# A change to a kernel

A Trainium2 kernel in raw Bass. Each change is traced through the code before it is run; then its result is given, and at the end why.

## The inputs

From the reference program:

~~~python
D_MODEL = 1024
BATCH = 1
SEQ = 512
DEPTH = 1
HEAD_DIM = 128
N_HEADS = D_MODEL // HEAD_DIM
GDN_HEADS = N_HEADS // 2
NSA_HEADS = N_HEADS - GDN_HEADS
GDN_WIDTH = GDN_HEADS * HEAD_DIM
NSA_WIDTH = NSA_HEADS * HEAD_DIM
GDN_CONV = 4
GDN_CHUNK = 64
CMP_BLOCK = 32
CMP_STRIDE = 16
SEL_BLOCK = 64
N_SELECT = 16
WINDOW = 512
Q_BLOCK = 128
D_FF = 2816
FFN_CONV = 3
N_GATES = 3
IN_SPLITS = (GDN_WIDTH, GDN_WIDTH, GDN_WIDTH, GDN_WIDTH, GDN_HEADS, GDN_HEADS,
             NSA_WIDTH, HEAD_DIM, HEAD_DIM, HEAD_DIM, HEAD_DIM, HEAD_DIM, HEAD_DIM,
             N_GATES * NSA_HEADS)
N_IN = 4 * GDN_WIDTH + 2 * GDN_HEADS + NSA_WIDTH + 6 * HEAD_DIM + N_GATES * NSA_HEADS
EPS = 1e-6
NEG_INF = -1e30
FORCE_BONUS = 1e4
CHUNK = 64
N_META = 16
META_PAD = (CHUNK - N_META % CHUNK) % CHUNK
RMS_EPS = 1e-6
GLA_HEADS = 4
GLA_DK = D_MODEL // 8
GLA_DV = D_MODEL // 4
GLA_GATE_RANK = 16
GLA_GATE_NORM = 16.0
GLA_QK = GLA_HEADS * GLA_DK
GLA_VW = GLA_HEADS * GLA_DV
def setup_inputs(seed=0):
    out = dict(first_inputs(seed))
    for name, value in second_inputs(seed + 1).items():
        if name != "x":
            out[name + "_2"] = value
    return out
def setup_inputs(seed=0):
    import zlib
    import numpy as np
    out = dict(_drawn_inputs(seed))
    spreads = {}
    factors = {'norm1_w': 4.274,
     'gdn_out_norm_w': 5.154,
     'nsa_q_norm_w': 8.0,
     'nsa_k_norm_cmp': 29.367,
     'nsa_k_norm_slc': 8.0,
     'nsa_k_norm_win': 8.0,
     'cmp_k_pos': 8.0,
     'cmp_v_pos': 61.259,
     'norm2_w': 3.692,
     'ffn_conv_b': 3.82,
     'gla_b_gate_2': 2.83,
     'gla_norm_w_2': 98.561,
     'ssd_d_2': 200.0,
     'ssd_norm_w_2': 182.304,
     'ln_final_w_2': 22.825,
     'ln_mix_w_2': 3.583,
     'ssd_conv_b_2': 32.753,
     'ln_ffn_w_2': 64.0}
    for name, (base, spread) in spreads.items():
        noise = np.random.default_rng([zlib.crc32(name.encode()), seed]).standard_normal(out[name].shape)
        drawn = base * np.exp(spread * noise) if base else spread * noise
        out[name] = __import__('jax').numpy.asarray(drawn.astype(out[name].dtype))
    for name, factor in factors.items():
        out[name] = (out[name] * factor).astype(out[name].dtype)
    return out
~~~

## The kernel

This version passes the check below. Parts that the changes do not touch are left out, as marked.

~~~python
import concourse.bass as bass
from concourse import mybir
from contextlib import ExitStack
F32 = mybir.dt.float32
R32 = mybir.dt.float32r
U32 = mybir.dt.uint32
ALU = mybir.AluOpType
ACT = mybir.ActivationFunctionType
AX = mybir.AxisListType
M, A_, S_ = ALU.mult, ALU.add, ALU.subtract
NEG = -1e30
EPS = 1e-6
class Mark:
    def __init__(self, name, sem, base):
        self.name, self.sem, self.base = name, sem, base
# ... lines 16 to 18 left out
    def wait_ge(self, mark, v):
        v += mark.base
        if v > self.met.get(mark.sem.name, 0):
            self.e.wait_ge(mark.sem, v)
            self.met[mark.sem.name] = v
    def then_inc(self, ins, mark):
        ins.then_inc(mark.sem, 1)
        self.sent[mark.name] = self.sent.get(mark.name, 0) + 1
        self.end = (mark, self.sent[mark.name])
    def settle(self):
        self.wait_ge(*self.end)
CHAINS = [
# ... lines 31 to 39 stand in the diff
    [("at_pv", 16), ("go_mm2", 8), ("ss_mm", 32)],
    [("g3_mm", 26), ("gsq_mm", 4), ("cb_mm", 4)],
    [("gall", 4), ("sg_mm", 16)],
    [("scv", 1), ("st_sq", 40)],
# ... lines 44 to 50 stand in the diff
    [("u_sr", 5), ("g1_sc", 5), ("go_hi", 4), ("gk_x", 4), ("pj_t", 16)],
    [("w1a", 10), ("g0_ex", 1), ("g2_sc", 5), ("go_c", 8), ("pj_tM", 4)],
# ... lines 53 to 66 stand in the diff
    [("dc_v", 3), ("g1_dv", 21), ("gk_c", 4), ("xd", 32)],
    [("g2_dv", 21), ("gkd", 4), ("yi", 16)],
# ... lines 69 to 87 left out
def weave(*gens):
    gens = [[g, n, 0.0] for g, n in gens]
    while gens:
        for x in list(gens):
            x[2] += x[1]
            while x[2] >= 1:
                x[2] -= 1
                if next(x[0], 0) == 0:
                    gens.remove(x)
                    break
                yield
def together(*gens):
    for _ in weave(*gens):
# ... lines 101 to 108 left out
def ts(e, out, a, s1, op0, s2=None, op1=None):
    if op1 is None:
        return e.tensor_scalar(out, a, s1, None, op0)
    return e.tensor_scalar(out, a, s1, s2, op0, op1)
def stt(e, out, a, x, b, op0, op1):
    return e.scalar_tensor_tensor(out=out, in0=a, scalar=x, in1=b, op0=op0, op1=op1)
def bc(ap, n):
    a = ap.unsqueeze(2)
    return a.to_broadcast([a.shape[0], a.shape[1], n])
def rep(ap, n):
    a = ap.unsqueeze(1)
# ... lines 120 to 124 left out
CONST = {}
GT = 128
ND = 512 - GT
# ... lines 128 to 164 left out
def _plan():
# ... lines 166 to 189 left out
    want("ada", 12, 24, 2048, False)
# ... lines 191 to 212 left out
def _build(nc, D, ctx):
    s = Sems(nc, ctx)
    def sb(name, shape, dt=F32, c=ctx):
        return c.enter_context(nc.sbuf_tensor(name, shape, dt))
    cst = sb("cst", [128, D["consts"].shape[1]])
    C = {k: cst[:, o:o + n] for k, (o, n) in CONST.items()}
# ... lines 219 to 239 left out
    ident = C["ident"]
    pm = bank[7]
    xd_ = nc.dram_tensor("x_spill", (128, 8, 512), F32).ap()
    gs_ = nc.dram_tensor("gate_spill", (128, 4, 512), F32).ap()
    yd_ = nc.dram_tensor("y_spill", (128, 8, 512), F32).ap()
    gg_ = nc.dram_tensor("gla_gates", (128, 16, 512), F32).ap()
# ... lines 246 to 252 stand in the diff
                sb(f"nr_{i}", [128, 4], F32, c))
    nb = {}
# ... lines 255 to 295 left out
    with ExitStack() as ar:
        x1 = sb("x1", [128, 8, 512], F32, ar)
        nb[1] = norm_bufs(1, ar)
        nb[2] = nb[1]
# ... lines 300 to 305 stand in the diff
        with ExitStack() as am:
            vt = sb("vt", [128, 4, 1024], F32, am)
# ... lines 308 to 311 left out
            msk = sb("msk", [128, 1024], U32, am)
# ... lines 313 to 322 left out
        with ExitStack() as a2:
            oh = sb("oh", [128, 8, 512], R32, a2)
            ol = sb("ol", [128, 8, 512], R32, a2)
# ... lines 326 to 376 left out
    gsel = sb("gsel", [128, 2, 128], U32)
    with ExitStack() as ar:
        s_ = sb("s_", [128, 16, 128], F32, ar)
        sr = sb("sr", [128, 256], F32, ar)
        top = sb("top", [128, 16, 16], F32, ar)
        tix = sb("tix", [128, 16, 16], U32, ar)
        sel = sb("sel", [128, 3, 128], F32, ar)
        red8 = sb("red8", [128, 2, 8], F32, ar)
        tops = [top, cols[:, 0:256].rearrange("p (n k) -> p n k", n=16), top, top]
        tixs = [tix, cst[:, 256:512].bitcast(U32).rearrange("p (n k) -> p n k", n=16), tix, tix]
        Ah = [sb(f"Ah{j}", [128, 4, 128], F32, ar) for j in range(2)]
        Bh = [sb(f"Bh{j}", [128, 4, 128], F32, ar) for j in range(2)]
        ub = [sb(f"ub{j}", [128, 1024], F32, ar) for j in range(2)]
# ... lines 390 to 395 stand in the diff
    best, pix, pa = by_h8(spare[:, 5, :]), by_h8(spare[:, 6, :].bitcast(U32)), by_h8(spare[:, 7, :].bitcast(U32))
    hT = hhu[:, :, 16:16 + GT]
# ... lines 398 to 404 stand in the diff
        pl = [sb(f"pl{j}", [128, 2, ND], R32, ar) for j in range(2)]
        with ExitStack() as a2:
# ... lines 407 to 410 left out
        fin = sb("fin", [128, 8, 512], F32, ar)
# ... lines 412 to 414 left out
    SLOT = {(n, i): k for k, (n, i, _, _) in enumerate(plan)}
# ... lines 416 to 464 left out
    def end_sc(a):
        a.then_inc(a.e.activation(dots[:, 0:1], C["ones"][:, 0:1], ACT.Copy), s("sc_end"))
    def end_ve(v):
        v.then_inc(v.e.memset(dots[:, 1:2], 0.0), s("ve_end"))
    def arrive(line, k):
        line.wait_ge(s("sc_end"), k)
        line.wait_ge(s("ve_end"), k)
# ... lines 472 to 495 left out
    def dense(p, name, n0, n1, per, kt, rhs, ready, place, free, sem, v0, s0=0):
# ... lines 497 to 518 left out
        for _ in g:
# ... lines 520 to 559 left out
    def norm_table(a):
        a.then_inc(a.e.activation(dots[:, 0:1], C["ones"][:, 0:1], ACT.Sqrt), s("sc"))
# ... lines 562 to 573 left out
    def norm_roots(a, i, src):
# ... lines 575 to 579 left out
        a.then_inc(a.e.activation(dots[:, 0:1], C["ones"][:, 0:1], ACT.Sqrt), s("sc"))
# ... lines 581 to 591 left out
    def norm_mean(v, i):
        nr = nb[i][2]
        v.wait_ge(s("st_mm"), 8 + i)
        v.then_inc(ts(v.e, nr[:, :], sum_bank(i)[:, 0:4], 1.0 / 1024, M, EPS, A_), s("ve"))
        v.settle()
        v.then_inc(v.e.reciprocal(nr[:, :], nr[:, :]), s("st_rc"))
    def norm_ve(v, i, src, wcol, shift=None, out=None):
# ... lines 599 to 608 left out
        for k in range(8):
            if out is not None:
                v.then_inc(stt(v.e, out[:, k, :], src[:, k, :], wcol[:, k:k + 1], bank[6][:, :], M, M), s("fin"))
# ... lines 612 to 614 left out
            v.then_inc(stt(v.e, nq[k % 3][:, :], src[:, k, :], wcol[:, k:k + 1], bank[6][:, :], M, M), s("nq"))
# ... lines 616 to 623 left out
    def ada_ve(v, i, k0, k1):
        v.wait_ge(s("scv"), 1)
        v.wait_ge(s(f"ring{SLOT['ada', i] % 4}"), 16 * (SLOT["ada", i] // 4 + 1))
        if i >= 19 and k0 == 0:
            v.wait_ge(s("ada"), ada_at[i - 3])
# ... lines 629 to 637 left out
    def ada_pe(p, i):
# ... lines 639 to 642 left out
        p.then_inc(ins, s("ada"))
# ... lines 644 to 661 left out
    def first_sc(a):
        a.e.dma_start(cols[:, :], D["cols"]).then_inc(s("cols").sem, 16)
        a.e.dma_start(cst[:, :], D["consts"]).then_inc(s("consts").sem, 16)
# ... lines 665 to 674 left out
    def first_ve(v):
# ... lines 676 to 681 left out
        v.wait_ge(s("ada"), 6)
# ... lines 683 to 686 left out
        v.then_inc(stt(v.e, scl[:, 0:8], modc[:, 8:16], 1.0, cc["norm1"], A_, M), s("mods"))
# ... lines 688 to 736 left out
    def units_root(a, x):
        r, c, _ = units_at(x)
        a.wait_ge(s("u_rc"), x + 1)
        a.then_inc(a.e.activation(ur[r, c], ur[r, c], ACT.Sqrt), s("u_sr"))
    def units_mean(v, x):
# ... lines 742 to 745 left out
        v.then_inc(ts(v.e, ur[r, c], bank[7][r, c], f, M, EPS, A_), s("ve"))
        v.settle()
        v.then_inc(v.e.reciprocal(ur[r, c], ur[r, c]), s("u_rc"))
    def units_scale(v, x):
        for j in range(*UNITS[x]):
            src, _, fac = unit[j]
            v.wait_ge(s("u_all"), j + 1)
            v.then_inc(stt(v.e, src, src, fac, bank[4 + j % 3][:, 0:src.shape[1]], M, M), s("u_fin"))
# ... lines 754 to 772 left out
    def blocks_ve(v, c):
# ... lines 774 to 778 left out
        v.then_inc(v.e.tensor_tensor(blk[:, 0:16, :], src[:, :, 0:31], bc(pos[:, 0:16], 31), A_), s("ve"))
        v.then_inc(v.e.tensor_tensor(blk[:, 16:32, :], src[:, :, 1:32], bc(pos[:, 16:32], 31), A_), s("blk"))
# ... lines 781 to 784 left out
    def decay_pe(p):
# ... lines 786 to 788 left out
        p.then_inc(mm(p, bank[3][:, 0:16], [(C["upper"], g16)], check=False), s("dc_mm"))
        p.then_inc(mm(p, bank[3][:, 16:32], [(C["ones"], g16)], check=False), s("dc_mm"))
# ... lines 791 to 808 left out
    def decay_ve(v):
# ... lines 810 to 812 left out
        v.then_inc(ts(v.e, nA[:, :], nA[:, :], -1.0, M), s("ve"))
# ... lines 814 to 816 left out
        v.then_inc(stt(v.e, u, u, 0.0, sm["v"][:, :, :], ALU.max, A_), s("ve"))
# ... lines 818 to 1048 left out
        for _ in range(j):
# ... lines 1050 to 1079 left out
    def lane_sc(a, j):
# ... lines 1081 to 1086 left out
        for _ in range(j):
            yield
        for i, what in enumerate(LANE):
# ... lines 1090 to 1103 left out
            elif what == "X0":
                a.then_inc(a.e.activation(t["X"], ps, ACT.Copy), sc)
# ... lines 1106 to 1109 left out
    def lane_ve(v, j):
        t, dv = chunk(j), s(f"g{j}_dv")
        ps = quad(bank[j][:, :])
        tt = v.e.tensor_tensor
        AT, XT, Y, X = t["AT"][:, :, :], t["XT"][:, :, :], t["Y"][:, :, :], t["X"]
        for _ in range(j):
            yield
        for i, what in enumerate(LANE):
# ... lines 1118 to 1123 left out
            if what == "v":
                v.then_inc(tt(t["v"], ps, bc(sm["beta"][:, j, :], 128), M), dv)
            elif what == "beta":
                v.then_inc(tt(AT, ps, Y, M), dv)
                v.then_inc(tt(Y, Y, rep(C["upper"], 4), M), s("ve"))
# ... lines 1129 to 1131 left out
            elif what == "qk":
# ... lines 1133 to 1135 left out
                v.then_inc(tt(XT, AT, rep(C["lvl0"], 4), M), s("ve"))
                v.settle()
                v.then_inc(tt(XT, rep(ident, 4), XT, S_), s(f"g{j}_rd"))
            elif what[0] == "Y":
                v.then_inc(tt(Y, ps, rep(C["lvl" + what[1]], 4), M), dv)
            elif what[0:2] == "XT":
                v.then_inc(tt(XT, XT, ps, S_), dv)
            else:
                v.then_inc(tt(X, X, ps, S_), dv)
# ... lines 1145 to 1216 left out
    def chain_ve(v):
        tt = v.e.tensor_tensor
        for n, step in enumerate(CHAIN):
# ... lines 1220 to 1222 left out
            for mt in range(4):
# ... lines 1224 to 1239 left out
                if n == at:
                    r = gor[:, mt, :]
                    v.wait_ge(s("go_mm"), mt + 1)
                    v.then_inc(ts(v.e, r, bank[3][:, 0:4], 1 / 128, M, EPS, A_), s("ve"))
                    v.settle()
                    v.then_inc(v.e.reciprocal(r, r), s("go_rc"))
                if n == CHAIN_AT["all", mt]:
                    v.wait_ge(s("go_all"), mt + 1)
                    v.wait_ge(s("gzl"), 16)
                    v.then_inc(stt(v.e, t["out"], t["out"], cc["gdnn"], quad(bank[3][:, :]), M, M), s("ve"))
# ... lines 1250 to 1342 left out
    def attn_ve(v):
# ... lines 1344 to 1348 left out
        for n in range(51):
            if n < 48:
                ps, s4 = bank[4 + n % 2], st[:, n % 8, :]
                v.wait_ge(s("at_s"), n + 1)
                v.then_inc(v.e.tensor_reduce(s4[:, 0:1], ps[:, 0:span_of(n)], AX.X, ALU.max), s("ve"))
                v.settle()
                v.then_inc(ts(v.e, s4[:, 1:2], s4[:, 0:1], -1e25, ALU.max, -SCL, M), s("at_mx"))
            if 1 <= n < 49:
# ... lines 1357 to 1360 left out
                v.then_inc(ts(v.e, s4[:, 3:4], s4[:, 2:3], 1e-30, ALU.max, gates[:, mt, 3 * h + br:3 * h + br + 1], M),
# ... lines 1362 to 1386 left out
    def mixer_ve(v):
# ... lines 1388 to 1391 left out
        v.wait_ge(s("ada"), ada_at[23])
        v.then_inc(v.e.tensor_tensor(modc[:, 16:48], pm[:, 16:48], cc["adab"][:, 16:48], A_), s("ve"))
        v.settle()
        v.then_inc(stt(v.e, scl[:, 8:16], modc[:, 32:40], 1.0, cc["norm2"], A_, M), s("ve"))
# ... lines 1396 to 1468 left out
    def res_ve(v, z, n, gate, sem):
        v.wait_ge(s("ff"), z + 1)
        v.then_inc(stt(v.e, x1[:, n, :], bank[z % 6][:, :], modc[:, gate + n:gate + n + 1], x1[:, n, :], M, A_), sem)
    def ffn_ve(v):
        arrive(v, 3)
# ... lines 1474 to 1482 left out
        for half in range(2):
            for n in range(22):
# ... lines 1485 to 1489 left out
                v.then_inc(ts(v.e, c[:, :], ps[:, :], w[:, 2:3], M, w[:, 3:4], A_), s("ve"))
                v.settle()
                v.then_inc(stt(v.e, c[:, 1:512], ps[:, 0:511], w[:, 1:2], c[:, 1:512], M, A_), s("ve"))
                v.settle()
                v.then_inc(stt(v.e, c[:, 2:512], ps[:, 0:510], w[:, 0:1], c[:, 2:512], M, A_), s("fc"))
# ... lines 1495 to 1502 left out
            for n in range(8):
                res_ve(v, 8 + 30 * half + 22 + n, n, 40, s("rd"))
                if half:
                    norm_add(v, 2, n - 1)
                if half and n == 7:
# ... lines 1508 to 1513 stand in the diff
        for i in range(4):
            w = tiles(take(p, "qk2", i), 2, 8)
# ... lines 1516 to 1538 left out
        def decays():
            p.wait_ge(s("g2w"), 16)
            for h in range(4):
                p.wait_ge(*((s("glo"), 2) if h < 2 else (s("G"), h - 1)))
                p.then_inc(mm(p, bank[4 + h % 2][:, :], [(g2w[:, 128 * h:128 * h + 128], glo[:, 16:528])]), s("G_mm"))
# ... lines 1544 to 1546 left out
            p.then_inc(ins, s("G_mm"))
        for i in range(4):
# ... lines 1549 to 1563 left out
            p.then_inc(mm3(p, bank[6 + i % 2][:, 0:256], [(mk(k), w(k)) for k in range(8)]), s("vm_mm"))
            gone("v2", i, s("vm_mm"), i + 1)
    def gla_in_sc(a):
        arrive(a, 4)
# ... lines 1568 to 1589 left out
    def gla_in_ve(v):
# ... lines 1591 to 1597 left out
                v.then_inc(v.e.tensor_copy(km[:, n - 4, :], ps[:, 0:16]), s("ve"))
# ... lines 1599 to 1608 left out
        for h in range(4):
            v.wait_ge(s("G_mm"), h + 1)
            v.then_inc(ts(v.e, G[:, h, :], bank[4 + h % 2][:, :], cc["bgate"][:, h:h + 1], A_), s("G"))
        v.wait_ge(s("G_mm"), 5)
# ... lines 1613 to 1616 left out
        for i in range(4):
            v.wait_ge(s("vm_mm"), i + 1)
# ... lines 1619 to 1640 left out
    def logs_ve(v):
        parts = ((lt, flat(G[:, :, :])), (ltm, flat(Gm[:, :, :])))
        v.wait_ge(s("gln"), 2)
        for l, z in parts:
            v.then_inc(stt(v.e, l, z, 0.0, l, ALU.min, S_), s("ve"))
        v.settle()
        for l, z in parts:
            v.then_inc(ts(v.e, l, l, 1 / 16, M), s("ve"))
        v.settle()
        for h in range(4):
            v.then_inc(v.e.tensor_tensor_scan(G[:, h, :], C["notfirst"], lt[:, 512 * h:512 * h + 512], 0.0, M, A_),
# ... lines 1652 to 1657 left out
    def gprep_sc(a, h):
        a.wait_ge(s("gcum"), 1)
        if h:
            a.wait_ge(s("gkd_mm"), h)
# ... lines 1662 to 1671 left out
    def gprep_ve(v, h):
        tt = v.e.tensor_tensor
# ... lines 1674 to 1684 left out
        v.then_inc(tt(kn, kh, eN, M), s("gkn"))
        v.then_inc(v.e.tensor_copy(glg[h % 2][:, :].unsqueeze(2), by8(eG)[:, :, 63:64]), s("ve"))
# ... lines 1687 to 1690 left out
        v.then_inc(ts(v.e, kdm[:, :], Gm[:, h, :], Gm[:, h, 15:16], S_, -1.0, M), s("gk_d"))
# ... lines 1692 to 1700 left out
    def gscan_pe(p):
# ... lines 1702 to 1721 left out
        for h in range(5):
# ... lines 1723 to 1733 left out
            if here:
# ... lines 1735 to 1739 left out
                p.then_inc(ins, s("gkd_mm"))
# ... lines 1741 to 1748 left out
            if here:
                qe = E[f"qe{h % 2}"]
                p.wait_ge(s("gkn"), h + 1)
# ... lines 1752 to 1821 left out
    def gscan_ve(v):
        def scan(h, c2):
            v.wait_ge(s("gS_mm"), 4 * h + c2 + 1)
            for c in range(2 * c2, min(2 * c2 + 2, 7)):
                v.settle()
                v.then_inc(stt(v.e, Sg[:, c + 1, :], Sg[:, c, :], glg[h % 2][:, c:c + 1],
                               bank[c2 % 2][:, 256 * (c % 2):256 * (c % 2) + 256], M, A_), s("gS"))
        v.wait_ge(s("msk"), 16)
        for h in range(5):
# ... lines 1831 to 1835 left out
            if here:
                v.wait_ge(s("gkd_mm"), h + 1)
                v.then_inc(ts(v.e, kdt[:, 0, :], bank[2][:, :], C["col01"][:, 0:1], M), s("ve"))
                v.then_inc(ts(v.e, kdt[:, 1, :], bank[2][:, :], C["col01"][:, 1:2], M), s("gkd"))
# ... lines 1840 to 1860 left out
            if h:
# ... lines 1862 to 1864 left out
                v.then_inc(ts(v.e, glr[:, :], bank[5][:, 0:4], 1 / 256, M, EPS, A_), s("ve"))
# ... lines 1866 to 1887 left out
        for k in range(9):
# ... lines 1889 to 1893 left out
            if k:
                v.wait_ge(s("oh"), k)
                v.then_inc(v.e.tensor_tensor(ol[:, k - 1, :], oT[:, k - 1, :], oh[:, k - 1, :].bitcast(F32), S_), s("ol"))
# ... lines 1897 to 2132 left out
        tt = v.e.tensor_tensor
# ... lines 2134 to 2161 left out
    def decays_ve(v, T):
        tt = v.e.tensor_tensor
# ... lines 2164 to 2173 left out
        if T == 4:
            v.wait_ge(s("dt_x"), 2)
            v.then_inc(stt(v.e, dtt[:, :, :], dtt[:, :, :], 0.0, x, ALU.max, A_), s("ve"))
            v.then_inc(ts(v.e, eac[:, 1, :], eac[:, 0, :], -1.0, M), s("ve"))
# ... lines 2178 to 2181 left out
            v.then_inc(ts(v.e, a2[:, :, 0:32], av[:, 0:4, :], C["col01"][:, 0:1], M), s("ve"))
            v.then_inc(ts(v.e, a2[:, :, 32:64], av[:, 0:4, :], C["col01"][:, 1:2], M), s("dt_av"))
        if T == 7:
            v.wait_ge(s("dt_c"), 2)
            v.then_inc(v.e.tensor_copy(flat(ac[:, :, :]), bank[3][:, 0:160]), s("ve"))
            v.settle()
            v.then_inc(ts(v.e, nac[:, :, :], ac[:, 0:4, :], -1.0, M), s("ve"))
            v.then_inc(tt(dtx, bank[3][:, 160:320], flat(ac[:, :, :]), S_), s("dt_v"))
        if T == 10:
# ... lines 2191 to 2194 left out
            v.then_inc(ts(v.e, t8[:, :, 0, :], x[:, 0:4, :], C["col01"][:, 0:1], M), s("ve"))
            v.then_inc(ts(v.e, t8[:, :, 1, :], x[:, 0:4, :], C["col01"][:, 1:2], M), s("ve"))
            v.then_inc(v.e.tensor_copy(te[:, 8, :], x[:, 4, :]), s("ve"))
    def scan_pe(p, t, o):
# ... lines 2199 to 2245 left out
        elif j == 3 and o in ((8, 12) if g < 3 else (8,)):
# ... lines 2247 to 2249 left out
            for n in range(4) if g == 3 else (0, 1) if o == 8 else (2, 3):
                if n >= 2 and g < 3:
                    p.wait_ge(s("yl"), 4 * g + n - 1)
                if n >= 2 and g == 3:
                    p.wait_ge(s("gbs"), 5 + n)
# ... lines 2255 to 2295 left out
    def scan_ve(v, t, o):
# ... lines 2297 to 2299 left out
        tt = v.e.tensor_tensor
        def add(c):
# ... lines 2302 to 2305 left out
            v.then_inc(tt(by_h(s1), by_h(s0), bc(eal[:, c, hs], 64), M), s("ve"))
# ... lines 2307 to 2309 left out
        def weigh(c):
            if 8 * g + c >= 1:
                v.wait_ge(s("ss_mm"), 8 * g + c)
            v.then_inc(tt(by_h(xe[(c + 1) % 2][:, :]), by_h(xsg[:, j, :]), bc(te[:, c, hs], 64), M), s("xe"))
        if o == -3 and j == 0:
# ... lines 2315 to 2318 left out
            v.then_inc(tt(by_h(xe[0][0:16, :]), by_h(xsm), bc(te[0:16, 8, hs], 64), M), s("xe"))
# ... lines 2320 to 2331 left out
        elif o == 2:
            v.then_inc(tt(by_h(xd[:, :]), by_h(xsg[:, j, :]), bc(dtt[:, j, hs], 64), M), s("ve"))
# ... lines 2334 to 2337 left out
        elif o == 3:
            v.wait_ge(s("pi_mm"), 8 * g + 2 * j + 2)
            v.then_inc(tt(by_h(yt[:, :]), by_h(bank[6][:, :]), bc(eac[:, j, hs], 64), M), s("yi"))
            if t:
                v.wait_ge(s("msq"), t)
            v.then_inc(tt(by_h(zt[:, :]), by_h(xsg[:, j, :]), bc(cc["dsk"][:, hs], 64), M), s("ve"))
# ... lines 2344 to 2354 left out
        elif o == 6 and j == 3:
            v.wait_ge(s("msq"), t + 1)
            m = ms[:, 16 + 4 * g:20 + 4 * g]
            v.then_inc(ts(v.e, m, ms[:, 4 * g:4 * g + 4], 1 / 512, M, EPS, A_), s("ve"))
            v.settle()
            v.then_inc(v.e.reciprocal(m, m), s("mrc"))
        elif o == 7 and j == 3:
# ... lines 2362 to 2364 left out
            v.then_inc(tt(dg[:, :, :], rep(ident, 4), bc(ms[:, 32 + 4 * g:36 + 4 * g], 128), M), s("dgd"))
        elif j == 3 and fin_at(g, o):
            for n in fin_at(g, o):
                y = fin_place(g, n)
                v.wait_ge(s("yo"), 4 * g + n + 1)
                v.then_inc(stt(v.e, y[:, 1, :], fin_bank(g, n)[:, :], cc["ssdn"][:, 4 * g + n:4 * g + n + 1],
# ... lines 2371 to 2406 left out
    def out2_pe(p):
# ... lines 2408 to 2424 left out
        for k0, k1 in ((0, 7), (7, 8)):
            for n in range(2):
                for k in range(k0, k1):
                    p.wait_ge(s("ml"), k + 1)
# ... lines 2429 to 2434 left out
    def out2_sc(a):
        for i in range(6):
            next_high(a, "upssd", i)
        for n in range(8):
            a.wait_ge(s("gm"), n + 1)
            a.then_inc(a.e.activation(hh[:, n, 16:528], mt[n % 3][:, :], ACT.Copy), s("mh"))
# ... lines 2441 to 2455 left out
    def out2_ve(v):
        tt = v.e.tensor_tensor
        for i in range(6):
            next_low(v, "upssd", i)
        def lower(n):
            v.wait_ge(s("mh"), n + 1)
            v.then_inc(tt(hl[:, n, 16:528], mt[n % 3][:, :], hh[:, n, 16:528].bitcast(F32), S_), s("ml"))
# ... lines 2463 to 2547 left out
    def top_idle(j):
        for _ in range((19 if j >= EARLY else 0) + 1 + 16 + 1 + 12 + 1):
            yield
    def top_sc(a, j):
        w3 = sel[:, 2, :].rearrange("p (h k) -> p h k", h=8)
        for _ in range((19 if j >= EARLY else 0) + 1 + 16 + 1 + 12):
            yield
        a.wait_ge(s("wdf"), j + 1)
        a.then_inc(a.e.activation(w3, w3, ACT.Exp), s("wex"))
        yield
    def top_ve(v, j):
        tt = v.e.tensor_tensor
        top, tix = tops[j], tixs[j]
        if j >= EARLY:
            for _ in range(3):
                yield
            v.wait_ge(s("sload"), 16 * (j - EARLY + 1))
            for n in range(16):
                top16(v, top[:, n, :], tix[:, n, :], s_[:, n, :], sr[:, 0:128])
# ... lines 2567 to 2570 left out
        pairs = top[:, :, :].rearrange("p (h c) k -> p h c k", c=2)
        v.then_inc(tt(cand[:, :, :].rearrange("p h (a b) -> p h a b", a=16),
                      pairs[:, :, 0, :].unsqueeze(3).to_broadcast([128, 8, 16, 16]),
                      pairs[:, :, 1, :].unsqueeze(2).to_broadcast([128, 8, 16, 16]), A_), s("ve"))
        v.settle()
        v.then_inc(v.e.tensor_copy(top[:, :, :], tix[:, :, :]), s("ve"))
        yield
        for h in range(8):
            top16(v, best[:, h, :], pix[:, h, :], cand[:, h, :], sr[:, :])
            yield
            yield
        for x, (op, by) in enumerate(((ALU.logical_shift_right, 4), (ALU.bitwise_and, 15))):
            v.settle()
            v.then_inc(ts(v.e, pa[:, :, :], pix[:, :, :], by, op), s("ve"))
            v.settle()
            v.then_inc(v.e.tensor_copy(paf[:, x, :], flat(pa[:, :, :])), s("ve"))
        yield
        for c in range(2):
            v.settle()
            places = eq[:, :, :].rearrange("p h (k a) -> p (h k) a", a=16)
            v.then_inc(tt(places, bc(paf[:, c, :], 16), rep(C["iota"][:, 0:16], 128), ALU.is_equal), s("ve"))
            yield
            yield
            v.settle()
            e4 = eq[:, :, :].rearrange("p h (k a) -> p h k a", k=16)
# ... lines 2596 to 2603 stand in the diff
            yield
            yield
        w3 = sel[:, 2, :].rearrange("p (h k) -> p h k", h=8)
        v.then_inc(tt(w3, best[:, :, :], best[:, :, 0:1].to_broadcast([128, 8, 16]), S_), s("wdf"))
        v.wait_ge(s("wex"), j + 1)
        v.then_inc(v.e.tensor_reduce(red8[:, 0, :], w3, AX.X, A_), s("ve"))
# ... lines 2610 to 2616 stand in the diff
            v.then_inc(v.e.tensor_copy(gsel[:, 1, :].bitcast(F32), sel[:, 2, :]), s("gsel"))
        yield
    def top_sy(y, j):
        if j >= EARLY:
            y.wait_ge(s("seld"), 2 * j)
            y.wait_ge(s(f"ssp{j % 2}"), 16)
# ... lines 2623 to 2638 stand in the diff
        yield
        yield
        yield
        for t, q in quads(j):
            if t >= 3:
                p.wait_ge(s("stg"), t - 2)
            p.wait_ge(s("ab"), t + 1)
# ... lines 2646 to 2648 left out
            p.then_inc(ins, s("ab_mm"))
            yield
            yield
        yield
# ... lines 2653 to 2659 stand in the diff
            b, place = t // 16, stage[t // 16 % 2]
            if b >= 2:
                a.wait_ge(s(f"wst{b % 2}"), 64 * (b // 2))
            a.wait_ge(s("ab_mm"), t + 1)
            a.then_inc(a.e.activation(place[:, :, 4 * (q % 16):4 * (q % 16) + 4].rearrange("p j t -> p t j"),
                                      quad(bank[5 + t % 3][:, :]), ACT.Copy), s("stg"))
            yield
            yield
        yield
# ... lines 2669 to 2677 stand in the diff
            if t >= 2:
                v.wait_ge(s("ab_mm"), t - 1)
            v.e.tensor_tensor(Bh[t % 2][:, :, :], rep(C["iota"], 4), bc(ijw[:, 1, 4 * q:4 * q + 4], 128), ALU.is_equal)
            yield
            for z in range(4):
                k = 4 * q + z
                ins = v.e.tensor_scalar(Ah[t % 2][:, z, :], C["iota"], ijw[:, 0, k:k + 1], ijw[:, 2, k:k + 1],
                                        ALU.is_equal, M)
            v.then_inc(ins, s("ab"))
            yield
        for _ in range(3):
            yield
    def spill(y, b, z):
        y.wait_ge(s("stg"), 16 * b + 16)
        y.e.dma_start(wd_[b, 16 * z:16 * z + 16].rearrange("s i x t -> i s (x t)"),
                      stage[b % 2][:, 32 * z:32 * z + 32, :].rearrange("p (s x) t -> p s (x t)", x=2)
                      ).then_inc(s(f"wst{b % 2}").sem, 16)
# ... lines 2695 to 2729 stand in the diff
            gather_ve(v, n)
            yield
    def choose_pe(p):
        yield from choose(turn_pe(p), top_idle, lambda j: hot_pe(p, j), rows_idle, start_pe(p))
# ... lines 2734 to 2740 stand in the diff
                          start_sy(y))
    def u_pe(p):
        for t in range(128):
# ... lines 2744 to 2747 left out
            mm3(p, bank[t % 4][:, 0:ND], [(w(t % 2, k), hkd(k)) for k in range(4)], stop=False)
            yield
            p.then_inc(mm3(p, bank[t % 4][:, 0:ND], [(w(t % 2, k), hkd(k)) for k in range(4, 8)], start=False), s("u_t"))
# ... lines 2751 to 2753 left out
    def u_sc(a):
        for t in range(128):
# ... lines 2756 to 2761 left out
            a.then_inc(a.e.activation(gst[t % 2][:, :], bank[t % 4][:, 0:ND], ACT.Gelu_apprx_tanh), s("ge_u"))
# ... lines 2763 to 2770 left out
    def u_sy(y):
        for t in range(128):
            if t % 2 == 0:
                loads(y, "u", t // 2, t // 2 + 1)
            yield
# ... lines 2776 to 2782 stand in the diff
        a.wait_ge(s("ssp0"), 16)
        together((u_sc(a), 1), (choose_sc(a), CHOOSE))
# ... lines 2785 to 2795 stand in the diff
        else:
            y.wait_ge(s("pl"), i - 2)
            for b in range(2):
                y.wait_ge(s(f"gst{b}"), 16 * (i + 1))
# ... lines 2800 to 2808 stand in the diff
    def upper(a, i):
        a.wait_ge(s("gw"), i + 1)
        if i >= 2:
            a.wait_ge(s("v_mm"), i - 1)
        a.then_inc(a.e.activation(ph[i % 2][:, :, :], gv[i % 3][:, :, :], ACT.Copy), s("ph"))
    def lower(v, i):
        v.wait_ge(s("ph"), i + 1)
        v.then_inc(v.e.tensor_tensor(pl[i % 2][:, :, :], gv[i % 3][:, :, :], ph[i % 2][:, :, :].bitcast(F32), S_), s("pl"))
    def turn_pe(p):
        p.wait_ge(s("sco"), 14)
        for x in range(2):
            for k in range(4 * x, 4 * x + 4):
                for n_, h_ in enumerate((hh, hl)):
                    ins = p.e.matmul(bank[4 + x][:, 128 * (k % 4):128 * (k % 4) + 128], h_[:, k, 16:16 + GT].bitcast(F32),
                                     ident, start=k % 4 == 0 and n_ == 0, stop=True, skip_group_check=True)
            p.then_inc(ins, s("hT_mm"))
        yield from turn_idle()
    def turn_sc(a):
# ... lines 2827 to 2831 left out
        for _ in range(6):
            yield
    RT, RU = ROWS[-2:]
    def ub_of(n):
        return n % 2 if n < RT else (2, 3, 4, 5, 0, 1)[(n - RT) % 6]
    def gather_po(g):
        g.wait_ge(s("gsel"), 2)
        for n in range(256):
            if n == RT:
                g.wait_ge(s("wst0"), WST[0])
# ... lines 2842 to 2844 left out
                g.wait_ge(s("gd"), n - 5)
            b = ub_of(n)
# ... lines 2847 to 2852 stand in the diff
        u = ub[b][:, :]
        if n == 0:
# ... lines 2855 to 2866 left out
        if m == 0:
            v.then_inc(ts(v.e, acc[:, :], u, gwt[:, 0:1], M), s("gd"))
        else:
            v.wait_ge(s("gd"), n)
            v.then_inc(stt(v.e, acc[:, :], u, gwt[:, m:m + 1], acc[:, :], M, A_), s("gd"))
# ... lines 2872 to 2877 left out
    def start_idle():
        for _ in range(7):
            yield
    def start_sy(y):
        for _ in range(3):
# ... lines 2883 to 2885 left out
        for _ in range(4):
            yield
    def start_pe(p):
        yield from start_idle()
    def start_sc(a):
        for _ in range(6):
            yield
        a.wait_ge(s("wst0"), WST[0])
        upper(a, 0)
        yield
    def start_ve(v):
        for _ in range(5):
            yield
        weigh(v, 0)
        weigh(v, 1)
        yield
# ... lines 2902 to 2908 stand in the diff
            for d in range(8):
                if i == 0 and d >= 4:
# ... lines 2911 to 2915 left out
                if i == 62:
                    p.wait_ge(s("gd"), 256)
                    ins = mm(p, vbank[d][:, 0:GT], [(acc[:, 128 * d:128 * d + 128], ident)], start=False, check=False)
# ... lines 2919 to 2936 left out
    def v_ve(v):
# ... lines 2938 to 2952 left out
        norm_ve(v, 4, x3, cc["lnfin"], out=fin)
    def v_sy(y):
# ... lines 2955 to 2961 left out
        for d in range(8):
            y.wait_ge(s("fin"), d + 1)
            y.e.dma_start(D["out"][:, d, :], fin[:, d, :]).then_inc(s("out").sem, 16)
# ... lines 2965 to 3001 left out
    def sync(e):
# ... lines 3003 to 3061 left out
        y.wait_ge(s("cv2"), 24)
# ... lines 3063 to 3070 left out
        arrive(y, 7)
# ... lines 3072 to 3092 left out
        for j in (2, 3):
            y.e.dma_start(sd_[j], flat(sall[:, IN_SALL[j], :, :])).then_inc(s(f"ssp{j % 2}").sem, 16)
        together((u_sy(y), 1), (choose_sy(y), CHOOSE))
# ... lines 3096 to 3101 stand in the diff
        block.gpsimd(pool)
        block.tensor(tensor)
        block.scalar(scalar)
        block.vector(vector)
        block.sync(sync)
def _layout(I):
# ... lines 3108 to 3124 left out
    o["ada"] = tmj(g["ada_w"], 256)
# ... lines 3126 to 3191 left out
def kernel(**inputs):
# ... lines 3193 to 3198 left out
    D = {}
    for name, a in arrays.items():
        D[name] = nc.dram_tensor("in_" + name, a.shape, _mybir.dt.from_np(a.dtype), kind="ExternalInput").ap()
    D["out"] = nc.dram_tensor("out_0", (128, 8, 512), _mybir.dt.float32, kind="ExternalOutput").ap()
# ... lines 3203 to 3206 left out
~~~

## The check

Each version is built for the chip and then run in the instruction-level simulator with its race detector on. The run must end, and the outputs must be finite and agree with the reference within bounds. A version can fail by a data race, a semaphore race, a deadlock, NaN or inf, wrong values, a read of memory that it has not written, or a refusal by the build. The simulator fills memory that was never written with NaN and refuses most reads of bytes that still belong to an earlier tile.

## Change 1, to the kernel above

~~~diff
--- before.py
+++ after.py
@@ -31,9 +31,9 @@
     [("ada_w", 2), ("w1", 24), ("at_s", 48), ("kV_mm", 3), ("ff", 68), ("qk_mm", 12), ("glo_mm", 2), ("vt_mm", 16),
      ("gk_t", 4), ("up_mm", 8), ("dt_mm", 1), ("x_mm", 48), ("gb_mm", 8), ("usk", 12), ("us", 8), ("w2", 8),
      ("wq_mm", 16), ("u_t", 128), ("v_mm", 63), ("vd", 8)],
-    [("ada", 22), ("G_mm", 5), ("vm_mm", 4), ("gkd_mm", 4), ("t_mm", 16), ("ijw_mm", 3)],
+    [("ada", 22), ("G_mm", 5), ("vm_mm", 4), ("gkd_mm", 4), ("t_mm", 16), ("ijw_mm", 2)],
     [("cmp_h", 4), ("tm_mm", 5), ("g0_mm", 26), ("co_mm", 4), ("gS0_mm", 4), ("dt_c", 2), ("dt_e", 1), ("z_mm", 32),
-     ("ab_mm", 96)],
+     ("ab_mm", 64)],
     [("u_mm", 15), ("at_t", 48), ("go_mm", 4), ("gat_mm", 4), ("tM_mm", 4)],
     [("u_all", 15), ("g1_mm", 26), ("wS_mm", 3), ("ga_mm", 16), ("tB_mm", 4)],
     [("me_mm", 1), ("cmp2", 2), ("dc_mm", 2), ("g2_mm", 26), ("go_all", 4), ("gS_mm", 16), ("tBm_mm", 4)],
@@ -44,7 +44,7 @@
     [("hi", 32), ("sco", 16), ("ge_u", 128)],
     [("sc_end", 9), ("wex", 4), ("ph", 64)],
     [("cvs", 12), ("dc_a", 4), ("at_ex", 48), ("c_o", 4), ("fs", 22), ("qk_a", 4), ("vt", 16), ("ga", 16), ("pj_x",
-     48), ("gbs", 8), ("mh", 8), ("stg", 96)],
+     48), ("gbs", 8), ("mh", 8), ("stg", 64)],
     [("hid", 2), ("me_a", 2), ("g0_sc", 5), ("go_sq", 4), ("fhi", 22), ("gln", 2), ("ge", 8), ("oh", 8), ("dt_x",
      3), ("pj_z", 32)],
     [("me_sq", 1), ("u_sq", 15), ("at_pt", 48), ("go_rt", 4), ("ge_x", 4), ("cv2s", 24)],
@@ -53,14 +53,14 @@
     [("at_hi", 16), ("gsq", 8), ("pj_tB", 4)],
     [("g1_ex", 1), ("g3_sc", 5), ("grt", 4), ("pj_tBm", 4)],
     [("g2_ex", 1), ("g3_ex", 1), ("sga", 16)],
-    [("ve", 1216), ("fin", 8)],
+    [("ve", 1219), ("fin", 8)],
     [("ada_sum", 22), ("go_rc", 4), ("r1", 8), ("fc", 44), ("qk_v", 8), ("glo", 2), ("G", 5), ("vm", 4), ("om", 8), ("up", 8), ("raw0", 2), ("dt_v", 2), ("ctm", 8), ("gm", 8), ("r2", 8), ("pq", 16), ("seld", 8),
      ("gw", 64), ("fr", 8)],
     [("mods", 1), ("nq", 32), ("wdf", 4), ("pl", 64)],
     [("h", 32), ("wsel", 4)],
-    [("ve_end", 9), ("ijw", 3)],
+    [("ve_end", 9), ("ijw", 2)],
     [("w1v", 2), ("blk", 2), ("u_rc", 5), ("at_mx", 48), ("state", 3), ("go_lo", 4), ("fg", 22), ("gcum", 1),
-     ("gkn", 4), ("ol", 8), ("cv2", 24), ("ml", 8), ("ab", 96)],
+     ("gkn", 4), ("ol", 8), ("cv2", 24), ("ml", 8), ("ab", 64)],
     [("cv", 12), ("tm", 5), ("at_p", 48), ("c_vn", 3), ("flo", 22), ("ge_d", 4), ("dt_av", 1), ("xe", 32)],
     [("u_fin", 15), ("at_lo", 16), ("go_m", 4), ("rd", 16), ("gk_d", 4), ("ss", 32)],
     [("me_v", 2), ("kc", 2), ("me_h", 1), ("g0_dv", 21), ("ge_n", 4), ("pj_cb", 4)],
@@ -246,7 +246,8 @@
     ys_ = nc.dram_tensor("ssd_spill", (12, 128, 2, 512), F32).ap()
     sd_ = nc.dram_tensor("score_spill", (4, 128, 2048), F32).ap()
     gd_ = nc.dram_tensor("gelu_spill", (64, 128, 2, ND), F32).ap()
-    wd_ = nc.dram_tensor("weight_spill", (6, 64, 128, 2, 64), F32).ap()
+    wd_ = nc.dram_tensor("weight_spill", (4, 64, 128, 2, 64), F32).ap()
+    sw_ = nc.dram_tensor("weight_scatter", (64, 2, 128, 128), F32).ap()
     def norm_bufs(i, c):
         return ([sb(f"nt{j}_{i}", [128, 512], F32, c) for j in range(2)],
                 [sb(f"nq{j}_{i}", [128, 512], F32, c) for j in range(3)],
@@ -300,6 +301,7 @@
         ffh = sb("ffh", [128, 11, 512], R32, ar)
         ffl = sb("ffl", [128, 11, 512], R32, ar)
         fcv = [sb(f"fcv{j}", [128, 512], F32, ar) for j in range(6)]
+        zeros = sb("zeros", [128, 2048], F32, ar)
     with ExitStack() as ar:
         oT = sb("oT", [128, 8, 512], F32, ar)
         qk = sb("qk", [128, 8, 512], F32, ar)
@@ -390,6 +392,8 @@
         stage = [sb(f"stage{j}", [128, 128, 64], F32, ar) for j in range(2)]
         gst = [sb(f"gst{j}", [128, ND], F32, ar) for j in range(2)]
         dot = sb("dot", [128, 128], F32, ar)
+        stok = sb("stok", [128, 4], F32, ar)
+    sidx, swt = cst[:, 256:384].bitcast(U32), cst[:, 384:512]
     by_h8 = lambda ap: ap.rearrange("p (h k) -> p h k", h=8)
     spare = hlu[:, :, 16:16 + GT]
     ijw, paf = spare[:, 0:3, :], spare[:, 3:5, :]
@@ -398,7 +402,8 @@
     cand = eq = s_[:, :, :].rearrange("p (h x) k -> p h (x k)", h=8)
     with ExitStack() as ar:
         gv = [sb(f"gv{j}", [128, 2, ND], F32, ar) for j in range(3)]
-        wv = [sb(f"wv{j}", [128, 6, 2, 64], F32, ar) for j in range(3)]
+        wv = [sb(f"wv{j}", [128, 4, 2, 64], F32, ar) for j in range(3)]
+        ws = [sb(f"ws{j}", [128, 2, 128], F32, ar) for j in range(3)]
         sb("past_choice", [128, 656], F32, ar)
         sb("ub_kept", [128, 2048], F32, ar)
         ph = [sb(f"ph{j}", [128, 2, ND], R32, ar) for j in range(2)]
@@ -1508,6 +1513,7 @@
                     norm_mean(v, 2)
                 next_low(v, "wdn", 8 * half + n)
         norm_ve(v, 2, x1, cc["lnmix"])
+        v.wait_ge(s("zw"), 128)
         end_ve(v)
     def gla_in_pe(p):
         p.wait_ge(s("me_h"), 1)
@@ -2596,8 +2602,8 @@
             v.then_inc(tt(e4, e4, pairs[:, :, c, :].unsqueeze(2).to_broadcast([128, 8, 16, 16]), M), s("ve"))
             yield
             yield
-            if j >= 2 and c == 0:
-                v.wait_ge(s("ijw_mm"), j - 1)
+            if j == 3 and c == 0:
+                v.wait_ge(s("ijw_mm"), 1)
             v.settle()
             v.then_inc(v.e.tensor_reduce(sel[:, c, :], eq[:, :, :].rearrange("p h (k a) -> p (h k) a", a=16), AX.X, A_),
                        s("seld"))
@@ -2610,7 +2616,13 @@
         v.settle()
         v.then_inc(v.e.reciprocal(red8[:, 1, :], red8[:, 0, :]), s("ve"))
         v.settle()
-        v.then_inc(tt(w3, w3, bc(red8[:, 1, :], 16), M), s("wsel"))
+        if j == 1:
+            v.then_inc(tt(swt.rearrange("p (h k) -> p h k", h=8), w3, bc(red8[:, 1, :], 16), M), s("wsel"))
+            v.then_inc(stt(v.e, sel[:, 0, :], sel[:, 1, :], 128.0, sel[:, 0, :], M, A_), s("ve"))
+            v.settle()
+            v.then_inc(ts(v.e, sidx, sel[:, 0, :], 128.0, M, stok[:, 0:1], A_), s("scr"))
+        else:
+            v.then_inc(tt(w3, w3, bc(red8[:, 1, :], 16), M), s("wsel"))
         if j == 0:
             v.then_inc(stt(v.e, gsel[:, 0, :], sel[:, 0, :], 128.0, sel[:, 1, :], M, A_), s("gsel"))
             v.wait_ge(s("wsel"), 1)
@@ -2623,16 +2635,38 @@
             y.e.dma_start(s_[:, :, :], sd_[j].rearrange("p (a b) -> p a b", a=16)).then_inc(s("sload").sem, 16)
         yield from top_idle(j)
     def quads(j):
-        return [(32 * j + q - 32, q) for q in range(32)]
-    WST = 192, 192
+        return [(32 * j + q - 64, q) for q in range(32)]
+    WST = 128, 128
+    def scatter_ve(v):
+        v.then_inc(v.e.tensor_tensor(sr[:, 0:128], ident, C["iota"], M), s("ve"))
+        v.settle()
+        v.then_inc(v.e.tensor_reduce(stok[:, 0:1], sr[:, 0:128], AX.X, A_), s("ve"))
+        v.settle()
+    def cleared_po(g):
+        arrive(g, 3)
+        g.then_inc(g.e.memset(zeros[:, :], 0.0), s("zr"))
+        g.wait_ge(s("zr"), 1)
+        flat_w = sw_.rearrange("i x b t -> (i x b t)").rearrange("(p n f) -> p n f", p=128, f=2048)
+        for n in range(8):
+            g.e.dma_start(flat_w[:, n, :], zeros[:, :]).then_inc(s("zw").sem, 16)
+    def scatter_po(g, k):
+        cells = sw_.rearrange("i x b t -> (i x b t)").unsqueeze(1)
+        if k == 0:
+            g.wait_ge(s("zw"), 128)
+            g.wait_ge(s("wsel"), 2)
+            g.wait_ge(s("scr"), 1)
+        if k and k % 16 == 0:
+            g.wait_ge(s("scat"), 16 * k)
+        g.e.indirect_dma_start(cells, bass.IndirectOffsetOnAxis(sidx[:, k:k + 1], 0), swt[:, k:k + 1],
+                               None, compute_op=ALU.add).then_inc(s("scat").sem, 16)
     def hot_pe(p, j):
         yield
         yield
         p.wait_ge(s("wsel"), j + 1)
-        if j == 1:
+        if j == 2:
             p.wait_ge(s("hT"), 2)
         else:
-            p.wait_ge(s("ijw"), j - 1)
+            p.wait_ge(s("ijw"), 1)
         for c in range(3):
             ins = tr(p, bank[4][:, 128 * c:128 * c + 128], sel[:, c, :])
         p.then_inc(ins, s("ijw_mm"))
@@ -2653,7 +2687,7 @@
     def hot_sc(a, j):
         for _ in range(5):
             yield
-        if j == 1:
+        if j == 2:
             a.wait_ge(s("ssp0"), 16)
             a.wait_ge(s("ssp1"), 16)
         for t, q in quads(j):
@@ -2669,9 +2703,9 @@
     def hot_ve(v, j):
         for _ in range(3):
             yield
-        v.wait_ge(s("ijw_mm"), j)
-        if j >= 2:
-            v.wait_ge(s("ab"), 32 * j - 32)
+        v.wait_ge(s("ijw_mm"), j - 1)
+        if j == 3:
+            v.wait_ge(s("ab"), 32)
         v.then_inc(v.e.tensor_copy(ijw, bank[4][:, 0:384].rearrange("p (c k) -> p c k", c=3)), s("ijw"))
         v.settle()
         for t, q in quads(j):
@@ -2695,35 +2729,39 @@
     def hot_sy(y, j):
         for z in range(4):
             yield
-            if j > 1:
-                spill(y, 2 * j - 3, z)
+            if j == 3:
+                spill(y, 1, z)
         yield
         for q in range(32):
             yield
             yield
             if 16 <= q < 20:
-                spill(y, 2 * j - 2, q - 16)
-        yield
-    ROWS = 0, 6, 26, 46, 66, 80
+                spill(y, 2 * j - 4, q - 16)
+        yield
+    ROWS = 0, 6, 22, 46, 70, 88
     def choose(turn, top, hot, rows, start):
         yield from turn
         yield from top(0)
         yield from weave((top(1), 1), (rows(ROWS[0], ROWS[1]), 0.2))
-        yield from weave((hot(1), 1), (top(2), 0.7), (rows(ROWS[1], ROWS[2]), 0.28))
-        yield from weave((hot(2), 1), (top(3), 0.7), (rows(ROWS[2], ROWS[3]), 0.28))
-        yield from weave((hot(3), 1), (rows(ROWS[3], ROWS[4]), 0.28))
+        yield from weave((top(2), 1), (rows(ROWS[1], ROWS[2]), 0.33))
+        yield from weave((hot(2), 1), (top(3), 0.7), (rows(ROWS[2], ROWS[3]), 0.33))
+        yield from weave((hot(3), 1), (rows(ROWS[3], ROWS[4]), 0.33))
         yield from rows(ROWS[4], ROWS[5])
         yield from start
     def turn_idle():
         for _ in range(8):
             yield
+    def turn_ve():
+        for _ in range(6):
+            yield
+        yield from turn_idle()
     def rows_idle(n0, n1):
         for _ in range(n0, n1):
             yield
     def rows_sy(y, n0, n1):
         for n in range(n0, n1):
             if n0 == ROWS[-2] and n - n0 < 4:
-                spill(y, 5, n - n0)
+                spill(y, 3, n - n0)
             yield
     def rows_ve(v, n0, n1):
         for n in range(n0, n1):
@@ -2734,7 +2772,7 @@
     def choose_sc(a):
         yield from choose(turn_sc(a), lambda j: top_sc(a, j), lambda j: hot_sc(a, j), rows_idle, start_sc(a))
     def choose_ve(v):
-        yield from choose(turn_idle(), lambda j: top_ve(v, j), lambda j: hot_ve(v, j), lambda m, n: rows_ve(v, m, n),
+        yield from choose(turn_ve(), lambda j: top_ve(v, j), lambda j: hot_ve(v, j), lambda m, n: rows_ve(v, m, n),
                           start_ve(v))
     def choose_sy(y):
         yield from choose(turn_idle(), lambda j: top_sy(y, j), lambda j: hot_sy(y, j), lambda m, n: rows_sy(y, m, n),
@@ -2776,7 +2814,7 @@
             y.wait_ge(s("ge_u"), t + 1)
             y.e.dma_start(gd_[t // 2][:, t % 2, :], gst[t % 2][:, :]).then_inc(s(f"gst{t % 2}").sem, 16)
             yield
-    CHOOSE = 1.95
+    CHOOSE = 1.68
     def experts_pe(p):
         together((u_pe(p), 1), (choose_pe(p), CHOOSE))
     def experts_sc(a):
@@ -2785,11 +2823,13 @@
     def experts_ve(v):
         arrive(v, 9)
         next_low(v, "u", 0)
+        scatter_ve(v)
         together((u_ve(v), 1), (choose_ve(v), CHOOSE))
     vbank = [bank[(4 + d) % 8] for d in range(8)]
     def fetch(y, i):
         if i < 3:
-            y.wait_ge(s("ab_mm"), 96)
+            y.wait_ge(s("ab_mm"), 64)
+            y.wait_ge(s("scat"), 2048)
             for b in range(2):
                 y.wait_ge(s(f"gst{b}"), 16 * (i + 1))
                 y.wait_ge(s(f"wst{b}"), WST[b])
@@ -2800,9 +2840,12 @@
         y.e.dma_start(gv[i % 3][:, :, :], gd_[i]).then_inc(s(f"gv{i % 3}").sem, 16)
         y.e.dma_start(wv[i % 3][:, :, :, :].rearrange("p b x t -> p b (x t)"),
                       wd_[:, i].rearrange("b i x t -> i b (x t)")).then_inc(s(f"gv{i % 3}").sem, 16)
+        y.e.dma_start(ws[i % 3][:, :, :], sw_[i].rearrange("x b t -> b x t")).then_inc(s(f"gv{i % 3}").sem, 16)
     def weigh(v, i):
-        v.wait_ge(s(f"gv{i % 3}"), 32 * (i // 3 + 1))
-        g4 = gv[i % 3][:, :, :].rearrange("p x (b t) -> p x b t", b=6)
+        v.wait_ge(s(f"gv{i % 3}"), 48 * (i // 3 + 1))
+        g3 = gv[i % 3][:, :, 0:128]
+        v.e.tensor_tensor(g3, g3, ws[i % 3][:, :, :], M)
+        g4 = gv[i % 3][:, :, 128:ND].rearrange("p x (b t) -> p x b t", b=4)
         for x in range(2):
             ins = v.e.tensor_tensor(g4[:, x], g4[:, x], wv[i % 3][:, :, x, :], M)
         v.then_inc(ins, s("gw"))
@@ -2847,6 +2890,9 @@
             g.e.indirect_dma_start(ub[b][:, :], None, D["urow" if n < 128 else "vrow"],
                                    bass.IndirectOffsetOnAxis(gsel[:, 0, n % 128:n % 128 + 1], 0)
                                    ).then_inc(s(f"ub{b}").sem, 16)
+            if n >= 6:
+                for k in range(3 * n - 18, min(3 * n - 15, 128)):
+                    scatter_po(g, k)
     GATHER_AT = [range(RU + (256 - RU) * i // 60, RU + (256 - RU) * (i + 1) // 60) if i < 60 else () for i in range(64)]
     def gather_ve(v, n):
         b, m = ub_of(n), n % 128
@@ -2902,7 +2948,7 @@
         lower(v, 0)
         yield
     def v_pe(p):
-        p.wait_ge(s("stg"), 96)
+        p.wait_ge(s("stg"), 64)
         for i in range(64):
             h_, l_ = take(p, "v", i)
             p.wait_ge(s("pl"), i + 1)
@@ -3096,6 +3142,7 @@
         v_sy(y)
     def pool(e):
         g = Line(e)
+        cleared_po(g)
         gprep_po(g)
         gather_po(g)
     with nc.Block() as block:
~~~

### Trace

1. Hunks, in order.
- CHAINS counts: ijw_mm and ijw 3→2; ab_mm, stg, ab 96→64; ve 1216→1219.
- wd_ shrinks to 4 blocks; new DRAM sw_ (64,2,128,128).
- `zeros` [128,2048] added to the FFN arena.
- `stok` added after `dot`; `sidx`, `swt` alias cst[:,256:512].
- wv cut to 4 blocks; `ws` x3 added.
- ffn_ve waits zw 128 before end_ve.
- top_ve: ijw_mm wait moved to j=3; j=1 produces swt, sidx and scr.
- quads, WST, and the hot_* tests shift from j=1..3 to j=2..3.
- scatter_ve, cleared_po, scatter_po are new; ROWS, choose, CHOOSE, turn_ve change.
- fetch waits scat 2048 and loads ws; weigh multiplies by ws; v_pe waits stg 64; pool calls cleared_po.

2. Counts. scatter_ve adds two ve increments, and the j=1 `stt(...)` adds one: 1216+3=1219. quads give t=32j+q-64: j=2 gives 0..31, j=3 gives 32..63, so ab, ab_mm and stg reach 64. hot runs twice: ijw and ijw_mm 2. wsel still increments once per j: 4. scr, zr, zw and scat are not in the printed chains; lines 69 to 87 and the body of Sems are left out.

3. Spills. b=t//16 is 0..3. hot_sy(2) emits spill 0 at q=16..19; hot_sy(3) emits 1 at its start and 2 in the middle; rows_sy emits 3 from n=70. Each is four DMAs of 16, so wst0 (b=0,2) and wst1 (b=1,3) both end at 128, equal to WST. hot_sc at b=2 waits wst0 64 before reusing stage[0], and spill 0 precedes on sync. Counts agree.

4. Arena offsets in bytes. Choice arena: s_ 0..8192, sr to 9216, top 10240, tix 11264, sel 12800, red8 12864, Ah 16960, Bh 21056, ub 21056..29248. Final arena: gv 3x3072=9216; wv 3x2048=6144 to 15360; ws 3x1024=3072 to 18432; past_choice 2624 to 21056; ub_kept to 29248. The old wv took 9216, the new wv plus ws the same, so ub stays protected. ws lies over Ah and Bh; is it fetched while PE reads them? fetch has `y.wait_ge(s("ab_mm"), 64)`, the last product. Covered.

5. Scatter address. Dense layout: wd_ is [b, s, i, x, t], j=2s+x from sel[1] and partition i from sel[0]. sw_ flat cell is ((2s+x)*128+i)*128+t. The code forms sel1*128+sel0, then *128+stok. Maximum 2097151, below 2^24, so fp32 holds it exactly, and the output is U32. stok is the row sum of ident*iota, the partition number. `ws` loads "x b t -> b x t", partition i. Correct.

6. Repeated cells. One scatter has 128 different tokens, so its cells differ. Could two scatters in flight hit one cell? Columns 16h..16h+15 belong to one head, whose 16 candidates name different pairs when the top indices are distinct. Different heads can pick the same expert, and the Trainium skill's page "DMA: Bandwidth & Descriptors" warns that an accumulate landing beside another access of the same bytes is lost. The line `if k and k % 16 == 0: g.wait_ge(s("scat"), 16 * k)` waits for every earlier head at k=16, 32, ..., 112. At k=16 the value 256 is all 16 issued; no later increment can fill it. Inside a head the cells are disjoint.

7. Sources of the scatter. k=0 waits wsel 2 (swt), scr 1 (sidx) and zw 128 (clearing). wsel 2 is the j=1 increment. swt and sidx overlay tixs[1]; its printed last use is `tensor_copy(top, tix)`, far earlier on the same engine with settles between. The passing code already used cst 256..511 as scratch there. Nothing printed rewrites them while scatters run.

8. Clearing. memset, zr 1, then eight DMAs: 128*8*2048=2097152 elements, all of sw_. zeros is reused by later arenas; ffn_ve waits zw 128 before end_ve, and phase 4 users arrive on that. Entry: `arrive(g, 3)`, as ffn_ve.

9. Pool order. n=6 issues its gather, then k=0..2; k=0 blocks until top(1) ends. Vector needs only rows 0..5 inside the top(1) weave, whose gathers were already issued. n=30 issues k=72..74; n=48 issues 126,127. 128*16=2048 matches fetch. That precedes n=70, where wst0 is awaited. No cycle.

10. sel and bank 4. top_ve(3) waits ijw_mm 1 before overwriting sel, hot(2)'s transposes. For j=2, the old readers of sel from j=1 are vector instructions and the finished Exp. hot_pe(3) waits ijw 1 before rewriting bank 4; hot_ve(2) waits ijw_mm 1, hot_ve(3) ijw_mm 2 and ab 32. hT moves to j=2, the first use. Sound.

11. weigh. gv columns 0..127 are tokens of j=1 and take ws; 128..383 are four blocks of 64. Three DMAs add 48 per use; fetch for i>=3 waits pl i-2, after weigh i-3. All three multiplies are on VectorE and disjoint; gw rides on the last.

12. turn_ve delays vector by 6 choose steps, about 3.6 steps of the u line at 1.68. Can ACT, stopped at wdf, withhold a high half that vector needs first? u_pe and u_sy show at least two yields within a t in part, and one load covers two t, so the lag is near one load. The lookahead in u_ve and u_sc is left out; this stays open, without a cycle shown.

13. stok. scatter_ve writes offset 98368 right after arrive 9. experts_sc waits ssp0 before writing gst (94784..97856), so sall's spill may still be read near there. sall's address and whatever next_low waits for are not printed; whether it reaches 98368 cannot be told. sr is vector scratch, so the other new write is ordered. The ts with an immediate and a pointer scalar has the form attn_ve uses.

14. Weighing. No printed line shows a fault. The open points are stok against sall's spill (a possible race), the lag of step 12 (a possible deadlock), and how the race detector treats sixteen unordered scatters. The riskiest new access is the accumulating scatter into sw_, closed by the `scat` wait every 16 columns and by fetch's wait for 2048. The forecast is a pass.

Verdict before the run: it passes the check (chance of passing: 66 in 100).

### Result

The version deadlocked.

~~~text
DeadlockException: Deadlock detected!
simulate(): machine quiescent with 14 timeline(s) still parked — deadlock:
  Core 0: DVE waits for ACT, ACT waits for DVE.
  Core 0: DVE is stuck at I-25459 (TensorTensor, kernel.py:449): whi (Sem181) is 135 and must be >= 136. ACT I-20581 (Activation, kernel.py:444) would add 1, but comes 2 instructions after I-20578, where ACT is stuck; 114 more instructions would add to it.
  Core 0: ACT is stuck at I-20578 (Activation, kernel.py:2562): mods (Sem122) is 34 and must be >= 35. DVE I-25462 (TensorTensor, kernel.py:2613) would add 1, but come
~~~

## Trying a fix

Step 12 left this open: `turn_ve` holds vector six choose steps back. `mods` 35 is 1+32+2, so ACT waits for `wdf` 2, which DVE I-25462 would post behind its wait for `whi` 136, whose increment follows ACT's parked Exp. The message is cut after "but come". Realigning the turns serves every handshake.

~~~diff
--- before.py
+++ after.py
@@ -2752,8 +2752,4 @@
         for _ in range(8):
             yield
-    def turn_ve():
-        for _ in range(6):
-            yield
-        yield from turn_idle()
     def rows_idle(n0, n1):
         for _ in range(n0, n1):
@@ -2773,5 +2769,5 @@
         yield from choose(turn_sc(a), lambda j: top_sc(a, j), lambda j: hot_sc(a, j), rows_idle, start_sc(a))
     def choose_ve(v):
-        yield from choose(turn_ve(), lambda j: top_ve(v, j), lambda j: hot_ve(v, j), lambda m, n: rows_ve(v, m, n),
+        yield from choose(turn_idle(), lambda j: top_ve(v, j), lambda j: hot_ve(v, j), lambda m, n: rows_ve(v, m, n),
                           start_ve(v))
     def choose_sy(y):
~~~

Vector again reaches `wdf` in the same round as ACT's Exp, so only high halves from rounds already traced precede it. No count or space changes. The new risk is row 70: vector waits there for a gather that needs `spill(2)`, which sync traces earlier, in `hot_sy(3)`; the low halves for the rounds before it should already be out. The `stok` write against the score spill also stays unproven. A pass is likelier than not. Chance of passing: 77 in 100.

The patched version passed the check.

The run confirms that removing `turn_ve` ends the deadlock and that the row 70 order held. The patch cures the fault and keeps the scatter, the new `ROWS` and `CHOOSE`; it gives up only vector's six-step stagger. The patched version was not run on a chip. The forecast's low halves rest on left-out lines of `u_ve`. The pass does not prove the `stok` write ordered against the score spill.

## Why change 1 failed

The deciding rule, from the code and the message, is that two in-order streams with crossed semaphore waits never move. The Trainium skill's page "PSUM — Partial Sum Buffer" calls the ScalarE and VectorE queues strict FIFO, so a chip would hang too (not run). Before the change vector, like PE and sync, took the 8-step `turn_idle`. Part of `turn_sc` is left out, but the 30 steps before `wdf` in `top_ve` match the 30 in `top_sc`, so with an 8-step turn there too vector issued `wdf` in the round in which ACT waited for it.

The trace in hindsight. Step 12 found the place and asked the right question: "Can ACT, stopped at wdf, withhold a high half that vector needs first?" It then left it open, "without a cycle shown", and step 14 ranked it below a pass. Step 14's sentence "No printed line shows a fault" was false: the extra yields of `turn_ve` stand in the diff, and they are the fault.

The assumption was that a lag near one load would be harmless. The printed code argued otherwise. `u_sy` yields twice per `t` and loads on even `t`, so the period is 4 steps of the `u` line and the lag, 6/1.68, about 3.6. Four `wdf` waits each sample that phase. How far ACT's high halves run ahead of vector's low halves is in left-out lines, so the printed code made a crossing likely but not certain; the message shows that `j` = 0 got through and `j` = 1 did not. The diff also gave the extra yields to one engine only, although `top_sc` and `top_ve` meet through `wdf` and `wex`.

The "No cycle" of step 9 holds only for Pool.

The doubts of steps 13 and 14 about `stok` and the sixteen scatters concern lines that the patched version keeps. The check raised nothing there, which settles nothing about a chip.

To carry over. When a change adds yields to one engine's line in a woven schedule, divide them by the weave rate to get the lag in steps of the other line. Then look at each wait of the engine ahead for an increment of the engine behind. If, before it posts that increment, the engine behind needs one that the waiting engine posts only after its wait, the two deadlock, however short the lag is. A lag near a whole handshake period makes such a crossing likely, and a lead already built up on the other line can absorb it.
